# Modulated hybrid layer with gated recurrence and sixteen routed experts

A Trainium2 kernel in Tile, and a series of changes to it. Each change is traced through the code, then its result is given.

The kernel normalizes and modulates the rows, runs a recurrent branch and a spatial gating branch, adds the residual, and then sends 128 rows to each of sixteen experts. Expert weights arrive as 2048-column units in twelve `raw` slots; `presplit` turns each unit into a `hi` part on ScalarE and a `lo` part on the engine it is given, and `up` and `down` multiply the parts on TensorE. PSUM tiles share the tag `bk`, one bank each. Under `tc.manual_schedule()` each engine keeps the order in which the code writes its instructions. Waits between engines are generated from recorded reads and writes, and a slot is released after every access of the tile that holds it.

## The inputs

The reference program's inputs, by name, type and shape:

~~~text
x: float32 [1, 1024, 1024]
c: float32 [1, 1024]
ctx: float32 [1, 256, 1024]
c_ctx: float32 [1024]
w_mod: float32 [1, 1024, 6144]
b_mod: float32 [1, 6144]
norm1_g: float32 [1, 1024]
norm2_g: float32 [1, 1024]
w_in: float32 [1, 1024, 2048]
sgu_g: float32 [1, 512]
sgu_w: float32 [1, 4, 128, 128]
sgu_b: float32 [1, 4, 128]
conv_w: float32 [1, 4, 512]
conv_b: float32 [1, 512]
rg_wa: float32 [1, 2, 8, 64, 64]
rg_ba: float32 [1, 2, 512]
rg_wi: float32 [1, 2, 8, 64, 64]
rg_bi: float32 [1, 2, 512]
rg_lam: float32 [1, 2, 512]
w_out: float32 [1, 1024, 1024]
w_router: float32 [1, 1024, 16]
w1: float32 [1, 16, 1024, 2048]
w3: float32 [1, 16, 1024, 2048]
w2: float32 [1, 16, 2048, 1024]
final_g: float32 [1024]
~~~

## The kernel

This version passes the check below. Parts that the changes do not touch are left out, as marked.

~~~python
from contextlib import ExitStack
import concourse.bass as bass
import concourse.tile as tile
from concourse import mybir
from concourse._compat import with_exitstack
F32 = mybir.dt.float32
F32R = mybir.dt.float32r
BF = mybir.dt.bfloat16
I32 = mybir.dt.int32
AF = mybir.ActivationFunctionType
OP = mybir.AluOpType
AX = mybir.AxisListType
S = 1024
D = 1024
CTX = 256
NE = 16
FE = 2048
P = 128
CAP = 128
EPS = 1e-6
RAW = 12
LA = 2
class Two:
    def __init__(self, tiles, n):
        self.tiles, self.n = tiles, n
    def __getitem__(self, ix):
        i = ix[1]
        if isinstance(i, slice):
            h = i.start // self.n
            assert (i.stop - 1) // self.n == h
            i = slice(i.start - h * self.n, i.stop - h * self.n)
        else:
            h, i = divmod(i, self.n)
        return self.tiles[h][(ix[0], i) + tuple(ix[2:])]
@with_exitstack
def hybrid_layer(ctx, tc, x, c, ctxt, c_ctx, w_mod, b_mod, norm1_g, norm2_g, w_in, sgu_g, sgu_w,
                 sgu_b, conv_w, conv_b, rg_wa, rg_ba, rg_wi, rg_bi, rg_lam, w_out, w_router,
                 w1, w3, w2, final_g, out):
    nc = tc.nc
    V, A, PE, G = nc.vector, nc.scalar, nc.tensor, nc.gpsimd
    x = x[0]
    ctxt = ctxt[0]
    out = out[0]
    w_mod, w_in, w_out, w_router = w_mod[0], w_in[0], w_out[0], w_router[0]
    w1, w3, w2 = w1[0], w3[0], w2[0]
    con = ctx.enter_context(tc.tile_pool(name="con", bufs=1))
    rawp = ctx.enter_context(tc.tile_pool(name="raw", bufs=RAW))
    psp = ctx.enter_context(tc.tile_pool(name="ps", bufs=8, space=bass.MemoryType.PSUM))
    drp = ctx.enter_context(tc.tile_pool(name="dr", bufs=1, space=bass.MemoryType.DRAM))
    ctx.enter_context(tc.manual_schedule())
    x2d = drp.tile([S, D], F32, name="x2d")
    hx2d = drp.tile([S, D], F32, name="hx2d")
    def bank(shape, name):
        return psp.tile(shape, F32, name=name, tag="bk")
    def raw(shape, dt, name):
        return rawp.tile(shape, dt, name=name, tag="raw")
    def raw2(shape, dt, name):
        n = shape[1] // 2
        return Two([raw([shape[0], n] + shape[2:], dt, name) for _ in range(2)], n)
    units, ready, pieces = [], {}, []
    nsplit, nused = [0], [0]
    def load_next(n=1, queue=nc.sync):
        for _ in range(n):
            which, w, e, u = pieces.pop(0)
            q, h = divmod(u, 2)
            r = 4096 // w.shape[2]
            t = raw([P, 2048], F32, "raw")
            src = w[e, q * P * r:(q + 1) * P * r, :].rearrange("(p k) f -> p (k f)", p=P)
            queue.dma_start(t, src[:, h * 2048:(h + 1) * 2048])
            units.append(((which, e, u), t))
    def plan(which, w, e):
        pieces.extend((which, w, e, u) for u in range(8))
    def load(which, w, e):
        plan(which, w, e)
        while pieces:
            load_next()
    def presplit(n, eng, pool=None):
        while nsplit[0] < min(len(units), n):
            s = units[nsplit[0]][1]
            hi = (pool or sp).tile([P, 2048], F32R, name="hi")
            lo = (pool or sp).tile([P, 2048], F32R, name="lo")
            A.activation(hi, s, AF.Copy)
            eng.tensor_tensor(lo, s, hi, op=OP.subtract)
            ready[nsplit[0]] = (hi, lo)
            nsplit[0] += 1
    def unit(key):
        n = nused[0]
        nused[0] += 1
        assert units[n][0] == key
        presplit(max(n + 1 + LA, min(n + 3 + LA, 8)), V)
        return ready.pop(n)
    plan("1", w1, 0)
    plan("3", w3, 0)
    ph1 = ExitStack()
    wbs, bps, p0s = ExitStack(), ExitStack(), ExitStack()
    wb = wbs.enter_context(tc.tile_pool(name="wb", bufs=2, side="right"))
    bp = bps.enter_context(tc.tile_pool(name="bp", bufs=1, side="right"))
    p0 = p0s.enter_context(tc.tile_pool(name="p0", bufs=1, side="right"))
    prm = p0.tile([72, P], F32, name="prm")
    prm2 = p0.tile([56, P], F32, name="prm2")
    nc.sync.dma_start(prm[0:8], c.rearrange("o (k p) -> (o k) p", p=P))
    A.dma_start(prm[8:16], c_ctx.rearrange("(k p) -> k p", p=P))
    A.dma_start(prm[16:64], b_mod.rearrange("o (k p) -> (o k) p", p=P))
    A.dma_start(prm[64:72], norm1_g.rearrange("o (k p) -> (o k) p", p=P))
    wcols = [1024, 1280, 0, 256, 1536, 1792]
    wraw = {}
    def wblk(n):
        if n // 2 not in wraw:
            t = wb.tile([P, 8, 2 * P], F32, name="wraw")
            col = wcols[n // 2]
            nc.sync.dma_start(t, w_in[:, col:col + 2 * P].rearrange("(k p) f -> p k f", p=P))
            wraw[n // 2] = t
        return wraw[n // 2][:, :, (n % 2) * P:(n % 2 + 1) * P]
    wm0 = {}
    ctx_sb = p0.tile([P, 2, D], F32, name="ctx_sb")
# ... lines 116 to 126 left out
    jp = con.tile([P, P], I32, name="jp")
    G.iota(jp, pattern=[[1, P]], base=0, channel_multiplier=-1)
    ident = con.tile([P, P], F32, name="ident")
    V.tensor_scalar(ident, jp, 0.0, None, op0=OP.is_equal)
    iota_s = con.tile([P, P], F32, name="iota_s")
    G.iota(iota_s, pattern=[[1, P]], base=0, channel_multiplier=0,
           allow_small_or_imprecise_dtypes=True)
    tv = con.tile([P, 8, NE, 2], F32, name="tv")
# ... lines 135 to 144 left out
    ones = con.tile([P, 2], F32, name="ones")
    V.memset(ones, 1.0)
    pos = con.tile([P, 8, NE], F32, name="pos")
    epst = con.tile([P, 1], F32, name="epst")
    V.memset(epst, EPS)
    stat = con.tile([P, 3, 10], F32, name="stat")
    prmT = con.tile([P, P], F32, name="prmT")
    cc = p0.tile([P, 16], F32, name="cc")
    pp = bank([P, P], "pp")
    PE.transpose(pp[:, :16], prm[:16], ident[:16, :16])
    V.tensor_copy(cc, pp[:, :16])
    def rstd(dst, ssq, m, n, gap=lambda: None):
        V.tensor_scalar(m, ssq, 1.0 / n, EPS, op0=OP.mult, op1=OP.add)
        A.activation(dst, m, AF.Ln)
        A.activation(dst, dst, AF.Exp, scale=-0.5)
        gap()
        V.tensor_mul(m, m, dst)
        gap()
        V.tensor_mul(m, m, dst)
        gap()
        V.tensor_scalar(m, m, -0.5, 1.5, op0=OP.mult, op1=OP.add)
        gap()
        V.tensor_mul(dst, dst, m)
    cs = con.tile([P, 8, 2], F32, name="cs")
    sc = p0.tile([P, 16], F32, name="sc")
# ... lines 170 to 174 left out
    cs4 = p0.tile([P, 8, 4], F32R, name="cs4")
    V.tensor_copy(cs4[:, :, 0:2], cs)
    V.tensor_sub(cs4[:, :, 2:4], cs, cs4[:, :, 0:2])
    mrow = p0.tile([4, 2048], F32, name="mrow")
    junk = p0.tile([P, D], F32, name="junk")
    def row_sq(v, o):
        A.activation(junk, v, AF.Square, accum_out=stat[:, 0, o:o + 1])
    def row_ln(o, n):
        G.tensor_scalar(stat[:, 1, o:o + n], stat[:, 0, o:o + n], 1.0 / D, EPS, op0=OP.mult, op1=OP.add)
        A.activation(stat[:, 2, o:o + n], stat[:, 1, o:o + n], AF.Ln)
        A.activation(stat[:, 2, o:o + n], stat[:, 2, o:o + n], AF.Exp, scale=-0.5)
    def row_nr(o, n):
        m, r = stat[:, 1, o:o + n], stat[:, 2, o:o + n]
        G.tensor_tensor(m, m, r, op=OP.mult)
        G.tensor_tensor(m, m, r, op=OP.mult)
        G.tensor_scalar(m, m, -0.5, 1.5, op0=OP.mult, op1=OP.add)
        G.tensor_tensor(r, r, m, op=OP.mult)
    def row_nrm(v, o):
        V.tensor_scalar(v, v, stat[:, 2, o:o + 1], None, op0=OP.mult)
    lam = prmT[:, 72:80]
    lt = p0.tile([P, 4, 8], F32, name="lt")
    c8 = con.tile([P, 2, 8], F32, name="c8")
# ... lines 197 to 214 left out
    def wsplit(n, eng=V):
        t = wblk(n)
        hi = wb.tile([P, 8, P], F32R, name="wh")
        lo = wb.tile([P, 8, P], F32R, name="wl")
        A.activation(hi, t, AF.Copy)
        eng.tensor_tensor(lo, t, hi, op=OP.subtract)
        return hi, lo
    pm = [bank([4, 512], "pm") for _ in range(4)]
    ctr = []
    def ctx_t(kp):
        p = bank([P, 2, CTX], "tp")
        for j in range(2):
            k = 2 * kp + j
            for t in range(2):
                PE.transpose(p[:, j, t * P:(t + 1) * P], ctx_sb[:, t, k * P:(k + 1) * P], ident)
        ctr.append(p)
    for k in range(8):
        hi = p0.tile([P, 2048], F32R, name="mhi", bufs=2)
        lo = p0.tile([P, 2048], F32R, name="mlo", bufs=2)
        for c0, n_ in (((0, 4),) if k < 7 else ((0, 1), (1, 1), (2, 1), (3, 1))):
            sl = slice(c0 * 512, (c0 + n_) * 512)
            A.activation(hi[:, sl], wm0[k][:, sl], AF.Copy)
# ... lines 237 to 255 left out
    for n in range(4):
        (A.copy if n % 2 else V.tensor_copy)(mrow[:, n * 512:(n + 1) * 512], pm[n])
    w_ = [wsplit(0), wsplit(1, G)]
    pt = bank([P, 16, 4], "pmt")
    for j in range(16):
        PE.transpose(pt[:, j], mrow[:, j * P:(j + 1) * P], ident[:4, :4])
    ctx_t(3)
    modc = con.tile([P, 16, 2], F32, name="modc")
    V.tensor_tensor(modc, pt[:, :, 0:2], prmT[:, 16:32].unsqueeze(2).to_broadcast([P, 16, 2]), op=OP.add)
    V.tensor_tensor(modc, pt[:, :, 2:4], modc, op=OP.add)
    A1 = con.tile([P, 8, 2], F32, name="A1")
    V.scalar_tensor_tensor(A1, modc[:, 8:16, :], 1.0,
# ... lines 268 to 274 left out
    NR = 6
    ring0 = p0.tile([P, NR, 512], F32, name="mt")
    later, nring = [], [0]
    def drain(n):
        while len(later) > n:
            later.pop(0)()
    def modsplit(srcs, k, s, hi, lo):
        w = 512 // len(srcs)
        n = nring[0]
        t = ring0[:, n % NR]
        for j, src in enumerate(srcs):
            d, sc_, sh_ = t[:, j * w:(j + 1) * w], A1[:, k + j, s:s + 1], sh1[:, k + j, s:s + 1]
            if n in (8, 9, 10, 11, 15, 19):
                A.activation(d, src, AF.Identity, bias=sh_, scale=sc_)
            else:
                V.tensor_scalar(d, src, sc_, sh_, op0=OP.mult, op1=OP.add)
        A.activation(hi, t, AF.Copy)
        if n % 4 == 1 and n > 3:
            G.tensor_tensor(lo, t, hi, op=OP.subtract)
        else:
            later.append(lambda: V.tensor_sub(lo, t, hi))
        nring[0] += 1
        drain(1)
    def cm_mm(p, w, act):
        for k in range(8):
            PE.matmul(p, w[0][:, k], act[0][:, k], start=(k == 0), stop=False)
            PE.matmul(p, w[1][:, k], act[0][:, k], start=False, stop=False)
            PE.matmul(p, w[0][:, k], act[1][:, k], start=False, stop=(k == 7))
    XX, XBT, GS, UU = {}, {}, {}, {}
    mcol = con.tile([P, 4, 8], F32, name="mcol")
    todo = [(g, k) for g in (0, 2, 1, 3) for k in range(8)]
    nload, ndone = [0], [0]
    def mod_load():
        n = nload[0]
        if n < len(todo):
            g, k = todo[n]
            nc.sync.dma_start(ring[:, n % 3], w_mod[k * P:(k + 1) * P, (2 + g) * D:(3 + g) * D])
            nload[0] += 1
    def mod_rows(cnt=1):
        for _ in range(cnt):
# ... lines 315 to 317 left out
            if k == 0:
                V.tensor_scalar(macc, row, cs[:, k, 0:1], None, op0=OP.mult)
            else:
                V.scalar_tensor_tensor(macc, row, cs[:, k, 0:1], macc, op0=OP.mult, op1=OP.add)
            ndone[0] += 1
            mod_load()
    def mod_cols():
        g = todo[ndone[0] - 1][0]
        p = bank([P, 8, 2], "pm")
        for j in range(8):
            PE.matmul(p[:, j], ring[:, 3, j * P:(j + 1) * P], ones, start=True, stop=True)
        V.tensor_tensor(mcol[:, g], p[:, :, 0], prmT[:, 32 + 8 * g:40 + 8 * g], op=OP.add)
    def xx_mm(b, part, w):
        p = bank([P, 512], "px")
        if part == 0:
            p = p[:, :CTX]
        cm_mm(p, w, (hcT, hxT.get(0), hxT.get(1))[part])
        XX[b, part] = p
    xp = [bank([P, 2, CTX], "px")]
    XX[0, 0], XX[1, 0] = xp[0][:, 0], xp[0][:, 1]
    for hf in range(2):
        hxT[hf] = (raw2([P, 8, 512], F32R, "hxh"), raw2([P, 8, 512], F32R, "hxl"))
    tsrc = {}
    def t_step(u):
        if u < 4:
            tsrc[u] = ctr[u]
            return
        hf, k = divmod(u - 4, 8)
        tsrc[u] = bank([P, 512], "tp")
        for t in range(4):
            PE.transpose(tsrc[u][:, t * P:(t + 1) * P], xh[hf][:, t, k * P:(k + 1) * P], ident)
    def m_step(u):
        p = tsrc.pop(u)
        if u < 4:
            modsplit([p[:, 0], p[:, 1]], 2 * u, 1, hcT[0][:, 2 * u:2 * u + 2].rearrange("p a b -> p (a b)"),
                     hcT[1][:, 2 * u:2 * u + 2].rearrange("p a b -> p (a b)"))
        else:
            hf, k = divmod(u - 4, 8)
            modsplit([p], k, 0, hxT[hf][0][:, k], hxT[hf][1][:, k])
    def x_step(u, n):
        hf, k = divmod(u - 4, 8)
        if u < 4:
            ks, act, p = (2 * u, 2 * u + 1), hcT, xp[0][:, n]
        else:
            if k == 0:
                XX[n, 1 + hf] = bank([P, 512], "px")
# ... lines 364 to 369 left out
    def sq(t):
        row_sq(xh[t // 4][:, t % 4], t)
    def nrm(*ts):
        for t in ts:
            row_nrm(xh[t // 4][:, t % 4], t)
    def ln(o, n):
        row_ln(o, n)
        row_nr(o, n)
    def lam_all():
        pp = bank([P, 56], "pp")
        PE.transpose(pp, prm2, ident[:56, :56])
        V.tensor_copy(prmT[:, 72:], pp)
        lam_consts()
    sq(0)
    sq(1)
    ln(0, 2)
    after = {1: lambda: (sq(2), sq(3), nrm(0, 1)), 2: lambda: ln(2, 2), 3: lambda: nrm(2, 3),
             4: lambda: sq(4), 5: lambda: sq(5), 6: lambda: sq(6), 7: lambda: (sq(7), ln(4, 4)),
             8: lambda: nrm(4), 9: lambda: (nrm(5), lam_all()), 10: lambda: nrm(6), 11: lambda: nrm(7)}
    done = [0, 0]
    def x_steps(*upto):
        for n in range(2):
            while done[n] <= upto[n]:
                x_step(done[n], n)
                done[n] += 1
    for u in range(20):
        t_step(u)
        m_step(u)
        after.get(u, lambda: None)()
        x_steps(u - 1 if u < 5 else u - 3, -1 if u < 4 else 3 if u < 7 else u - 3 if u < 15 else max(12, u - 8))
    drain(0)
    x_steps(19, 0)
    wu = wsplit(4)
    x_steps(0, 19)
    p0s.close()
    pu = ph1.enter_context(tc.tile_pool(name="pu", bufs=1))
    uT = pu.tile([P, 4, S], F32, name="uT")
    hs = raw2([P, 4, S], F32, "hs")
    gts = ExitStack()
    gp = gts.enter_context(tc.tile_pool(name="gp", bufs=1, side="right"))
    gwh = gp.tile([P, 4, P], F32R, name="gwh")
    gwl = gp.tile([P, 4, P], F32R, name="gwl")
    G.memset(gwh.bitcast(F32), 0.0)
    G.memset(gwl.bitcast(F32), 0.0)
    XB = CTX + S
    gwr = {}
    def load_gw(b):
        t = gp.tile([P, 2, 2, 64], F32, name="gwr", bufs=2)
        for ty, src in enumerate((rg_wa, rg_wi)):
            for hh in range(2):
                nc.sync.dma_start(t[hh * 64:(hh + 1) * 64, ty], src[0, :, 2 * b + hh].rearrange("d i j -> i d j"))
        gwr[b] = t
    def conv(b, part):
        p = XX.pop((b, part))
        if part == 0:
            XBT[b] = gp.tile([P, XB], F32, name="xb", bufs=2)
# ... lines 426 to 430 left out
        def cw(j):
            return prmT[:, 104 + 4 * j + b:105 + 4 * j + b]
# ... lines 433 to 439 left out
    XS = {}
    def xb_split(b):
        xb = XBT[b]
        xbh = bp.tile([P, XB], F32R, name="xbh", tag="bh")
        xbl = bp.tile([P, XB], F32R, name="xbl", tag="bl")
        A.activation(xbh, xb, AF.Copy)
        V.tensor_sub(xbl, xb, xbh)
        XS[b] = (xbh, xbl)
    def gw_split(b):
        gr_ = gwr.pop(b)
        for hh in range(2):
            pr_ = slice(hh * 64, (hh + 1) * 64)
            s_ = gr_[pr_].rearrange("p a c j -> p (a c) j")
            A.activation(gwh[pr_, :, pr_], s_, AF.Copy)
            V.tensor_sub(gwl[pr_, :, pr_], s_, gwh[pr_, :, pr_])
    def gates_a(b):
        xb = XBT.pop(b)
        xbh, xbl = XS.pop(b)
        r = gp.tile([P, 2, XB], F32, name="gr")
        i = gp.tile([P, 2, XB], F32, name="gi")
        t = gp.tile([P, 2, XB], F32, name="gt")
        def mm(p, m, s0, n):
            PE.matmul(p, gwh[:, m], xbh[:, s0:s0 + n], start=True, stop=False)
            PE.matmul(p, gwl[:, m], xbh[:, s0:s0 + n], start=False, stop=False)
            PE.matmul(p, gwh[:, m], xbl[:, s0:s0 + n], start=False, stop=True)
# ... lines 465 to 478 left out
        for dr in range(2):
            j = 4 * dr + b
            q = bp.tile([P, XB], F32, name="gq", tag="bh")
# ... lines 482 to 485 left out
    def gates_sqrt(b):
        t = GS[b][2]
        if b < 3:
            gw_split(b + 1)
        A.activation(t[:, 0], t[:, 0], AF.Sqrt)
        if b < 3:
            xb_split(b + 1)
        A.activation(t[:, 1], t[:, 1], AF.Sqrt)
# ... lines 494 to 502 left out
    def cm_block(n, w):
        UU[n] = [bank([P, 512], "pu") for _ in range(2)]
        for hf in range(2):
            cm_mm(UU[n][hf], w, hxT[hf])
    def u_evac(b):
        p = UU.pop(4 + b)
        for hf in range(2):
            A.activation(uT[:, b, hf * 512:(hf + 1) * 512], p[hf], AF.Copy)
    def load_wv(h):
        t = wb.tile([P, 8, 2 * P], F32, name="wvr", tag="wraw")
        nc.sync.dma_start(t, w_in[:, 512 + h * 256:768 + h * 256].rearrange("(k p) f -> p k f", p=P))
        return t
# ... lines 515 to 564 left out
    pr = ph1.enter_context(tc.tile_pool(name="pr", bufs=1))
    recT = [pr.tile([P, 4, S], F32R, name=n) for n in ("rech", "recl")]
    wvs = ExitStack()
    wvp = wvs.enter_context(tc.tile_pool(name="wvp", bufs=1, side="right"))
    wv = {}
    def split_wv(h, t):
        if h == 0:
            hi = wvp.tile([P, 8, 2 * P], F32R, name="wvh")
            lo = wvp.tile([P, 8, 2 * P], F32R, name="wvl")
# ... lines 574 to 577 left out
        else:
            wv[h] = []
            for k in range(0, 8, 4):
                hi = wb.tile([P, 4, 2 * P], F32R, name="wvh1", tag="wh")
                lo = wb.tile([P, 4, 2 * P], F32R, name="wvl1", tag="wl")
# ... lines 583 to 585 left out
    GG = {}
    def g_gelu(b, hf):
        t = pr.tile([P, 512], F32, name="gg", bufs=2)
        A.activation(t, UU[8 + b][hf], AF.Gelu_apprx_tanh)
        (V if hf else G).tensor_tensor(t, t, hs[:, b, hf * 512:(hf + 1) * 512], op=OP.mult)
        GG[b, hf] = t
    def g_split(b, hf):
        t = GG.pop((b, hf))
        sl = slice(hf * 512, (hf + 1) * 512)
        A.activation(recT[0][:, b, sl], t, AF.Copy)
        V.tensor_sub(recT[1][:, b, sl], t, recT[0][:, b, sl])
# ... lines 597 to 605 left out
    def row_bcast(dst, col):
        for h in range(2):
            p = bank([P, 512], "rb")
            for j in range(4):
                PE.transpose(p[:, j * P:(j + 1) * P],
                             col[:, 4 * h + j:4 * h + j + 1].to_broadcast([P, P]), ident)
            A.activation(dst[h] if isinstance(dst, list) else dst[:, h * 512:(h + 1) * 512], p, AF.Copy)
# ... lines 613 to 615 left out
    g1row = [wvp.tile([P, 512], F32, name=f"g1row{n}") for n in range(2)]
# ... lines 617 to 620 left out
    pv = ph1.enter_context(tc.tile_pool(name="pv", bufs=1))
    vst = pv.tile([P, 3, 32], F32, name="vst")
    PV = {}
# ... lines 624 to 634 left out
    def v_evac(t):
        p = PV.pop(t)
        A.activation(gv[:, t], p, AF.Gelu_apprx_tanh)
        junk = psp.tile([P, 512], F32, name="junk2", tag="bk")
        for h in range(4):
            A.activation(junk[:, h * P:(h + 1) * P], gv[:, t, h * P:(h + 1) * P], AF.Square,
                         accum_out=vst[:, 0, 4 * t + h:4 * t + h + 1])
    def v_norm(h):
        rstd(vst[:, 2, 16 * h:16 * h + 16], vst[:, 0, 16 * h:16 * h + 16], vst[:, 1, 16 * h:16 * h + 16], P)
        for t in range(4 * h, 4 * h + 4):
            g3 = gv[:, t].rearrange("p (h c) -> p h c", h=4)
            V.tensor_tensor(g3, g3, vst[:, 2, 4 * t:4 * t + 4].unsqueeze(2).to_broadcast([P, 4, P]),
                            op=OP.mult)
    SPA = {}
    def spatial_mm(t):
        SPA[t] = p = bank([P, 4, P], "ss")
        for h in range(4):
            PE.matmul(p[:, h], gv[:, t, h * P:(h + 1) * P], wsT[:, h], start=True, stop=True)
    def spatial_ew(t, eng=None):
        p = SPA.pop(t)
        for h in range(4):
            V.scalar_tensor_tensor(gv[:, t, h * P:(h + 1) * P], p[:, h], prmT[:, 124 + h:125 + h],
                                   brow[:, h], op0=OP.mult, op1=OP.add)
        (eng or G).tensor_tensor(uT[:, :, t * P:(t + 1) * P], uT[:, :, t * P:(t + 1) * P],
                        gv[:, t].rearrange("p (h c) -> p h c", h=4), op=OP.mult)
    YH = {}
    def y_split(t):
        yh = pe_.tile([P, 4, P], F32R, name="yh", bufs=2)
        yl = pe_.tile([P, 4, P], F32R, name="yl", bufs=2)
        A.activation(yh, uT[:, :, t * P:(t + 1) * P], AF.Copy)
        (G if t else V).tensor_tensor(yl, uT[:, :, t * P:(t + 1) * P], yh, op=OP.subtract)
        YH[t] = (yh, yl)
    wo = {}
    def load_wo(h):
        return [(k, load_wo2(h, k)) for k in (0, 2)]
    def load_wo2(h, k):
        t = wb.tile([P, 2, D], F32, name="wor", tag="wraw")
        nc.sync.dma_start(t, w_out[h * 512 + k * P:h * 512 + (k + 2) * P].rearrange("(k p) f -> p k f", p=P))
        return t
    def scale_wo(h, ts):
        for k, t in ts:
            for n in range(2):
                v = t[:, :, n * 512:(n + 1) * 512]
                G.tensor_tensor(v, v, g1row[n][:, None, :].to_broadcast([P, 2, 512]), op=OP.mult)
    def split_wo(h, ts):
        wo[h] = (raw2([P, 4, D], F32R, "woh"), raw2([P, 4, D], F32R, "wol"))
        hi, lo = wo[h]
        for k0, t in ts:
            for k in range(2):
                A.activation(hi[:, k0 + k], t[:, k], AF.Copy)
                V.tensor_sub(lo[:, k0 + k], t[:, k], hi[:, k0 + k])
    wsr = wb.tile([P, 4, P], F32, name="wsr", tag="wraw")
# ... lines 687 to 696 left out
    wsT, brow = [pr.tile([P, 512], F32, name="gg", bufs=2).rearrange("p (h q) -> p h q", h=4) for _ in range(2)]
    nc.sync.dma_start(brow.rearrange("p a b -> p (a b)"),
                      bass.AP(tensor=sgu_b.tensor, offset=sgu_b.offset, ap=[[0, P], [1, 512]]))
    p = bank([P, 4, P], "ws")
    for h in range(4):
# ... lines 702 to 730 left out
    split_wo(0, wor0)
    wvs.close()
    wbs.close()
    pes = ExitStack()
    pe_ = pes.enter_context(tc.tile_pool(name="pe", bufs=1, side="right"))
    y_split(0)
# ... lines 737 to 740 left out
    A2 = pe_.tile([P, D], F32, name="A2row")
    SH2 = pe_.tile([P, D], F32, name="SH2row")
    a2c = pe_.tile([P, 8], F32, name="a2c")
    wr = pe_.tile([P, 8, NE], F32, name="wr")
# ... lines 745 to 747 left out
    def x_load(t):
        XR[t] = pe_.tile([P, D], F32, name="xr", bufs=2)
        nc.sync.dma_start(XR[t], x[t * P:(t + 1) * P])
    x_load(0)
    x_load(1)
    load_next(2)
    affs = tv[:, :, :, 1]
    ss = pe_.tile([P, 8, 8], F32, name="ss8")
    groups = ((0,), (1, 2), (3, 4), (5,), (6,), (7,))
    WS, SS = [[pe_.tile([P, 64], F32, name=f"{c_}{i}") for i in range(2)] for c_ in "WS"]
    for w in WS:
        G.memset(w, 0.0)
    WS, SS = [[v_[i % 2][:64 * len(g_)] for i, g_ in enumerate(groups)] for v_ in (WS, SS)]
    tri = pe_.tile([P, P], BF, name="tri")
    V.tensor_scalar(tri, jp, 0.0, None, op0=OP.is_gt)
    oneb = pe_.tile([P, P], BF, name="oneb")
    G.memset(oneb, 1.0)
    pre = [pe_.tile([P, 2, 12, NE], BF, name=f"pre{i}") for i in range(4)]
    for v in pre:
        G.memset(v, 0.0)
    def out_mm(t, h, ks=range(4), ns=(0, 1)):
        ts = slice(t * P, (t + 1) * P)
        if t not in PW:
            PW[t] = [bank([P, 512], "pw") for _ in range(2)]
        yh, yl = (recT[0][:, :, ts], recT[1][:, :, ts]) if h else YH[t]
        pw = PW[t]
        wh, wl = wo[h]
        for k in ks:
# ... lines 776 to 780 left out
            for n in ns:
                PE.matmul(pw[n], yl[:, k], wh[:, k, n * 512:(n + 1) * 512], start=False, stop=en)
    fills = []
    fills2, done2 = [], [0]
    def fill(n=1):
        for _ in range(n):
            if fills and not callable(fills[0]) and done2[0] >= fills[0]:
                fills.pop(0)
            if fills and callable(fills[0]):
                fills.pop(0)()
            if fills2:
                fills2.pop(0)()
                done2[0] += 1
    def wait2():
        fills.append(done2[0] + len(fills2))
    def res_add(t, n):
        xr = XR[t][:, n * 512:(n + 1) * 512]
        V.tensor_add(xr, PW[t][n], xr)
    def qkp(v, q0, nq):
        return v[:, q0 * 256:(q0 + nq) * 256].rearrange("t (q k p) -> t q p k", q=nq, k=2)
    def qpk(v, q0, nq):
        return v[:, q0 * 256:(q0 + nq) * 256].rearrange("t (q p k) -> t q p k", q=nq, k=2)
    def scaled(dst, v, q0, nq):
        G.tensor_tensor(qkp(dst, q0, nq), qpk(v, q0, nq), qpk(A2, q0, nq), op=OP.mult)
    def norm2_a(t):
# ... lines 806 to 808 left out
        TM[t] = pe_.tile([P, D], F32, name="tm")
        scaled(TM[t], xr, 0, 4)
        nc.sync.dma_start(x2d[t * P:(t + 1) * P], xr)
        H2[t] = pe_.tile([P, D], F32, name="hx2", bufs=2)
        A.activation(H2[t], xr, AF.Square, accum_out=ss[:, t, 0:1])
    def norm2_b(t):
        hx2 = H2[t]
        tm = TM.pop(t)
        rstd(ss[:, t, 1:2], ss[:, t, 0:1], ss[:, t, 2:3], D, fill)
        fill()
        V.scalar_tensor_tensor(hx2, tm, ss[:, t, 1:2], SH2, op0=OP.mult, op1=OP.add)
        nc.sync.dma_start(hx2d[t * P:(t + 1) * P], hx2)
    HT, PL = {}, {}
    def router_t(t, hs=(0, 1)):
        hx2 = H2[t]
        if t not in HT:
            HT[t] = pe_.tile([P, 8, P], F32, name="hxT2")
        for h in hs:
            p = bank([P, 4, P], "ht")
            for k in range(4):
                PE.transpose(p[:, k], hx2[:, (4 * h + k) * P:(4 * h + k + 1) * P], ident)
            A.activation(HT[t][:, 4 * h:4 * h + 4], p, AF.Copy)
    def router_mm(t):
        hT = HT.pop(t)
        PL[t] = pl = bank([P, NE], "pl")
        for k in range(8):
            PE.matmul(pl, hT[:, k], wr[:, k], start=(k == 0), stop=(k == 7))
    def router_sm(t):
        pl = PL.pop(t)
        V.tensor_reduce(ss[:, t, 4:5], pl, axis=AX.X, op=OP.max, negate=True)
        ex = pe_.tile([P, NE], F32, name="ex", bufs=2)
        A.activation(ex, pl, AF.Exp, bias=ss[:, t, 4:5], accum_out=ss[:, t, 5:6])
        fill()
        V.reciprocal(ss[:, t, 6:7], ss[:, t, 5:6])
        fill()
        V.tensor_scalar(affs[:, t], ex, ss[:, t, 6:7], None, op0=OP.mult)
    def router_w(t):
        pt = bank([NE, P], "pt")
        PE.transpose(pt, affs[:, t], ident)
        i = [t in g_ for g_ in groups].index(True)
        w, st = WS[i], 32 * len(groups[i])
        o = 32 * (t - groups[i][0])
        for h in range(2):
            A.activation(w[o + st * h:o + st * h + NE], pt[:, h * 64:(h + 1) * 64], AF.Copy)
    def bt(n, f):
        nm = "bt" if f is fills else "bt2"
        return pe_.tile([n, CAP], F32, name=nm, bufs=3)
    def q_bitonic(n, v, dst, f=fills):
        h = CAP // 2
        while h:
            o = dst if h == 1 else bt(n, f)
            def step(o=o, v=v, h=h):
                a = v.rearrange("p (n two h) -> p n two h", two=2, h=h)
                b = o.rearrange("p (n two h) -> p n two h", two=2, h=h)
                V.tensor_tensor(b[:, :, 0], a[:, :, 0], a[:, :, 1], op=OP.max)
                V.tensor_tensor(b[:, :, 1], a[:, :, 0], a[:, :, 1], op=OP.min)
            f.append(step)
            v = o
            h //= 2
    def q_sort(i, dst, f=fills):
        s, w = SS[i], WS[i]
        n = s.shape[0] // 2
        for r in range(0, 64, 8):
            f.append(lambda r=r: V.max(s[:, r:r + 8], w))
            if r + 8 < 64:
                f.append(lambda r=r: V.match_replace(w, s[:, r:r + 8], w, -1.0))
        c_ = pe_.tile([n, CAP], F32, name="bc" if f is fills else "bc2")
        def join():
            V.tensor_copy(c_[:, 64:][:, ::-1], s[n:])
            V.tensor_copy(c_[:, :64], s[:n])
        f.append(join)
        q_bitonic(n, c_, dst, f)
    def q_fold(s, dst):
        z = pe_.tile([32, CAP], F32, name="bz")
        m = bt(32, fills)
        fills.append(lambda: V.tensor_copy(z[:, ::-1], s[32:64]))
        fills.append(lambda: V.tensor_tensor(m, s[:32], z, op=OP.max))
        q_bitonic(32, m, dst)
    def q_merge(a, b, dst, f=fills):
        m = bt(32, f)
        f.append(lambda: V.tensor_tensor(m, a, b[:, ::-1], op=OP.max))
        q_bitonic(32, m, dst, f)
    LP = pe_.tile([64, CAP], F32, name="LP")
    LS = [pe_.tile([32, CAP], F32, name=f"LS{i}") for i in range(2)]
    L1, L3, L4, L5 = [pe_.tile([32, CAP], F32, name=f"L{i}") for i in (1, 3, 4, 5)]
# ... lines 894 to 900 left out
    tm = pe_.tile([P, D], F32, name="tm")
    row_bcast(tm, mcol[:, 1])
    V.tensor_copy(qkp(SH2, 0, 4), qpk(tm, 0, 4))
    fgc = con.tile([P, 8], F32, name="fgc")
    fgr = pe_.tile([8, P], F32, name="fgr", tag="bc")
# ... lines 906 to 941 left out
    xr, hx2, tm = XR[7], pe_.tile([P, D], F32, name="hx2", bufs=2), pe_.tile([P, D], F32, name="tm")
# ... lines 943 to 971 left out
    fill(1)
    ph1.close()
    tvr = ctx.enter_context(tc.tile_pool(name="tvp", bufs=1)).tile([P, 8, NE, 4], F32R, name="tvr")
    sp = ctx.enter_context(tc.tile_pool(name="sp", bufs=LA + 1))
# ... lines 976 to 984 left out
    fill(2)
    V.reciprocal(rs, rs)
    fill(1)
    for h in range(2):
        sl = slice(h * 512, (h + 1) * 512)
        V.scalar_tensor_tensor(hx2[:, sl], tm[:, sl], rs, SH2[:, sl], op0=OP.mult, op1=OP.add)
        router_t(7, (h,))
    nc.sync.dma_start(hx2d[7 * P:], hx2)
    load_next(2)
    presplit(1, G)
    router_mm(7)
    fill(12)
    router_sm(7)
    router_w(7)
    A.activation(tvr[:, :, :, 1], affs, AF.Copy)
    for i in (0, 3):
        A.activation(tvr[:, :, :, i], tv[:, :, :, 0], AF.Copy)
    assert not fills
    q_sort(5, L5)
    while fills or fills2:
        fill()
    presplit(2, G)
    m = bt(32, fills)
    V.tensor_tensor(m, LS[0], L5[:, ::-1], op=OP.max)
    T = pe_.tile([32, 1], F32, name="T")
    V.tensor_reduce(T, m, axis=AX.X, op=OP.min)
    V.tensor_sub(tvr[:, :, :, 2], affs, tvr[:, :, :, 1])
    pb = bank([P, 32], "pb")
    PE.transpose(pb, T.to_broadcast([32, P]), ident[:32, :32])
    tbb = pb[:, None, :NE].to_broadcast([P, 8, NE])
    ge = pe_.tile([P, 2, 8, NE], F32, name="ge")
    V.tensor_tensor(pre[0][:, 0, 4:], affs, tbb, op=OP.is_gt)
    V.tensor_tensor(pre[0][:, 1, 4:], affs, tbb, op=OP.is_equal)
    for i in range(3):
        V.tensor_add(pre[i + 1][:, :, 4:], pre[i][:, :, 4:], pre[i][:, :, 4 - 2 ** i:12 - 2 ** i])
    pg = bank([P, 8, NE], "pg")
    PE.matmul(pg, tri, pre[0][:, 0, 4:], start=True, stop=False)
    PE.matmul(pg, oneb, pre[3][:, 0, 3:11], start=False, stop=True)
    pq = bank([P, 8, NE], "pq")
    PE.matmul(pq, tri, pre[0][:, 1, 4:], start=True, stop=False)
    PE.matmul(pq, oneb, pre[3][:, 1, 3:11], start=False, stop=False)
    PE.matmul(pq, oneb, pre[3][:, 0, 11:12].to_broadcast([P, 8, NE]), start=False, stop=True)
    gt, eq = ge[:, 0], ge[:, 1]
    FAR = 4096.0
    V.scalar_tensor_tensor(gt, pg, -FAR, pre[0][:, 0, 4:], op0=OP.add, op1=OP.mult)
    V.scalar_tensor_tensor(eq, pq, -FAR, pre[0][:, 1, 4:], op0=OP.add, op1=OP.mult)
    V.scalar_tensor_tensor(pos, gt, FAR, eq, op0=OP.add, op1=OP.add)
    presplit(3, G)
    pes.close()
    mp = ctx.enter_context(tc.tile_pool(name="mp", bufs=1))
    sxs = ExitStack()
    sx = sxs.enter_context(tc.tile_pool(name="sx", bufs=2))
    xe, ix, xT, sg, hT = {}, {}, {}, {}, {}
    OH = {}
    def route_oh(e):
        oh = mp.tile([P, 8, P], F32R, name="oh", tag="xe", bufs=2)
        V.tensor_tensor(oh, iota_s[:, None, :].to_broadcast([P, 8, P]),
                        pos[:, :, e:e + 1].to_broadcast([P, 8, P]), op=OP.is_equal)
        OH[e] = oh
    def route(e):
        oh = OH.pop(e)
        p = bank([P, 4], "pr")
        for t in range(8):
            PE.matmul(p, oh[:, t], tvr[:, t, e, :], start=(t == 0), stop=(t == 7))
        i = mp.tile([P, 1], I32, name="ix", bufs=4)
        g = mp.tile([P, 1], F32, name="gate", bufs=4)
        V.tensor_copy(i, p[:, 0:1])
        V.tensor_reduce(g, p[:, 1:3], axis=AX.X, op=OP.add)
        if e == NE - 1:
            V.tensor_copy(ixf, p[:, 0:1])
        ix[e] = (i, g)
        xe[e] = mp.tile([P, D], F32, name="xe", bufs=2)
        G.indirect_dma_start(out=xe[e], out_offset=None, in_=hx2d,
                             in_offset=bass.IndirectOffsetOnAxis(ap=i[:, :1], axis=0))
    def transpose_x(e):
        pool = mb if e % 2 else mp
        hi = pool.tile([P, 8, P], F32R, name="xth")
        lo = pool.tile([P, 8, P], F32R, name="xtl")
        for h in range(2):
            p = bank([P, 4, P], "xp")
            for k in range(4):
                PE.transpose(p[:, k], xe[e][:, (4 * h + k) * P:(4 * h + k + 1) * P], ident)
            A.activation(hi[:, 4 * h:4 * h + 4], p, AF.Copy)
            V.tensor_sub(lo[:, 4 * h:4 * h + 4], p, hi[:, 4 * h:4 * h + 4])
        xT[e] = (hi, lo)
    def up(which, e, mid):
        pt = [bank([P, 512], "h" + which) for _ in range(4)]
        hi, lo = xT[e]
        for k in range(8):
            wh, wl = unit((which, e, k))
            for bs in (((0, 1), (2, 3)) if k == 0 else ((0, 1, 2, 3),)):
                for b in bs:
                    PE.matmul(pt[b], hi[:, k], wh[:, b * 512:(b + 1) * 512], start=(k == 0), stop=False)
                for b in bs:
                    PE.matmul(pt[b], hi[:, k], wl[:, b * 512:(b + 1) * 512], start=False, stop=False)
                for b in bs:
                    PE.matmul(pt[b], lo[:, k], wh[:, b * 512:(b + 1) * 512], start=False, stop=(k == 7))
            if k in mid:
                mid[k]()
        return pt
    def silu(e, pt):
        sg[e] = []
        for b in range(4):
            s = mb.tile([P, 4, P], F32, name="sg", bufs=4)
            A.activation(s.rearrange("t j p -> t p j"), pt[b].rearrange("t (p j) -> t p j", j=4), AF.Silu)
            sg[e].append(s)
    def hidden(e, pt):
        for b in range(4):
            s = sg[e][b]
            V.tensor_mul(s, s, pt[b].rearrange("t (p j) -> t j p", j=4))
    def transpose_h(e, bs):
        for b in bs:
            p = bank([P, 4, P], "hp")
            for j in range(4):
                PE.transpose(p[:, j], sg[e][b][:, j], ident)
            hi = mb.tile([P, 4, P], F32R, name="hth", bufs=4)
            lo = mb.tile([P, 4, P], F32R, name="htl", bufs=4)
            A.activation(hi, p, AF.Copy)
            V.tensor_sub(lo, p, hi)
            hT[e, b] = (hi, lo)
    def down(e, mid={}):
        pt = [bank([P, 512], "ye") for _ in range(2)]
        for u in range(8):
            wh, wl = unit(("2", e, u))
            hi, lo = hT[e, u // 2]
            for j2 in range(2):
                j = (u % 2) * 2 + j2
                st_, en = (u == 0 and j2 == 0), (u == 7 and j2 == 1)
                for n in range(2):
                    PE.matmul(pt[n], hi[:, j], wh[:, j2 * 1024 + n * 512:j2 * 1024 + n * 512 + 512],
                              start=st_, stop=False)
                for n in range(2):
                    PE.matmul(pt[n], hi[:, j], wl[:, j2 * 1024 + n * 512:j2 * 1024 + n * 512 + 512],
                              start=False, stop=False)
                for n in range(2):
                    PE.matmul(pt[n], lo[:, j], wh[:, j2 * 1024 + n * 512:j2 * 1024 + n * 512 + 512],
                              start=False, stop=en)
            if u in mid:
                mid[u]()
        ye = mb.tile([P, D], F32, name="ye")
        i, g = ix[e]
        for n in range(2):
            V.scalar_tensor_tensor(ye[:, n * 512:(n + 1) * 512], pt[n], g, g2row[:, n * 512:(n + 1) * 512],
                                   op0=OP.mult, op1=OP.mult)
        if e + 1 < NE:
            G.indirect_dma_start(out=x2d, out_offset=bass.IndirectOffsetOnAxis(ap=i[:, :1], axis=0),
                                 in_=ye, in_offset=None, compute_op=OP.add)
        return ye
    load_next(2)
    route_oh(0)
    route(0)
    load_next(1, G)
    while pieces:
        load_next()
    presplit(4, V, sx)
    route_oh(1)
    presplit(5, V, sx)
    g2row = mp.tile([P, D], F32, name="g2row")
    row_bcast(g2row, mcol[:, 3])
    transpose_x(0)
    p1 = up("1", 0, {1: lambda: route(1)})
    sxs.close()
    mb = ctx.enter_context(tc.tile_pool(name="mb", bufs=1))
    silu(0, p1)
    ixf = mp.tile([P, 1], F32, name="ixf")
    for e in range(NE):
        nxt = e + 1 < NE
        if nxt:
            load("1", w1, e + 1)
        if e < NE - 2:
            load("2", w2, e)
        if nxt:
# ... lines 1157 to 1161 left out
        mid = {}
        if nxt:
            mid[2] = lambda: transpose_x(e + 1)
        if e + 2 < NE:
            mid[3] = lambda: route_oh(e + 2)
            mid[6] = lambda: route(e + 2)
        if nxt:
            hidden(e, up("3", e, mid))
            p1 = up("1", e + 1, {2: lambda: transpose_h(e, (0, 1)), 4: lambda: transpose_h(e, (2, 3))})
            silu(e + 1, p1)
            if e + 2 < NE:
                down(e)
        else:
            A.preload_act_table_set("sqrt_and_others")
            iw = mp.tile([P, S], F32, name="iw", tag="xe", bufs=2)
            G.iota(iw, pattern=[[1, S]], base=0, channel_multiplier=0, allow_small_or_imprecise_dtypes=True)
            ohT = mp.tile([P, S], F32R, name="ohT", tag="xth")
            V.tensor_scalar(ohT, iw, ixf, None, op0=OP.is_equal)
            fg = mp.tile([P, D], F32, name="fg", tag="xe", bufs=2)
            row_bcast(fg, fgc)
            hidden(e, up("3", e, mid))
            down(e - 1, {u: lambda b=b: transpose_h(e, (b,)) for b, u in enumerate((1, 3, 5, 7))})
    xf = [raw2([P, 4, D], F32, "xf") for _ in range(2)]
    fs = mp.tile([P, 3, 8], F32, name="fs")
    for q in range(4):
        nc.sync.dma_start(xf[q // 2][:, q % 2 * 2:q % 2 * 2 + 2],
                          x2d[q * 256:(q + 1) * 256].rearrange("(t p) d -> p t d", p=P))
    ye = down(NE - 1)
    yh = mb.tile([P, D], F32R, name="yh", tag="xth")
    yl = mb.tile([P, D], F32R, name="yl", tag="xtl")
# ... lines 1192 to 1195 left out
    FP, XS = {}, {}
# ... lines 1197 to 1208 left out
    def residual(t):
        v = xf[t // 4][:, t % 4]
        for n in range(2):
            V.tensor_add(v[:, n * 512:(n + 1) * 512], v[:, n * 512:(n + 1) * 512], FP[t][n])
        XS[t] = [v]
    fo = {}
    def square(t):
        if t not in fo:
            fo[t] = raw([P, 2, D], F32, "fo")
        w = D // len(XS[t])
        for n, v in enumerate(XS[t]):
            A.activation(fo[t][:, 1, n * w:(n + 1) * w], v, AF.Square, accum_out=fs[:, n, t:t + 1])
        m = epst
# ... lines 1222 to 1225 left out
    GM = set()
    def gains(t):
        fo[t] = raw([P, 2, D], F32, "fo")
        G.tensor_tensor(fo[t][:, 0], XS[t][0], fg, op=OP.mult)
        GM.add(t)
    def finish(t):
        o, r = fo[t][:, 0], fs[:, 2, t:t + 1]
        V.reciprocal(r, r)
        w = D // len(XS[t])
        for n, v in enumerate(XS[t]):
            sl = slice(n * w, (n + 1) * w)
            if t in GM:
                V.tensor_scalar(o, o, r, None, op0=OP.mult)
            else:
                V.scalar_tensor_tensor(o[:, sl], v, r, fg[:, sl], op0=OP.mult, op1=OP.mult)
        nc.sync.dma_start(out[t * P:(t + 1) * P], o)
# ... lines 1242 to 1271 left out
_INS = ['x', 'c', 'ctx', 'c_ctx', 'w_mod', 'b_mod', 'norm1_g', 'norm2_g', 'w_in', 'sgu_g', 'sgu_w',
        'sgu_b', 'conv_w', 'conv_b', 'rg_wa', 'rg_ba', 'rg_wi', 'rg_bi', 'rg_lam', 'w_out', 'w_router',
        'w1', 'w3', 'w2', 'final_g']
_OUTS = [((1, 1024, 1024), 'float32')]
def kernel(**inputs):
# ... lines 1277 to 1283 left out
    for name in _INS:
        a = _np.ascontiguousarray(inputs[name])
        arrays[f"in_{name}_dram"] = a
        args.append(nc.dram_tensor(f"in_{name}_dram", a.shape, _mybir.dt.from_np(a.dtype),
                                   kind="ExternalInput").ap())
    for i, (shape, dtype) in enumerate(_OUTS):
        dt = _mybir.dt.from_np(_np.dtype(dtype))
        args.append(nc.dram_tensor(f"out_{i}_dram", shape, dt, kind="ExternalOutput").ap())
# ... lines 1292 to 1294 left out
    got = tuple(r.results[0][f"out_{i}_dram"] for i in range(len(_OUTS)))
    return got[0]
~~~

## The check

Each version is built for the chip and then run in the instruction-level simulator with its race detector on. The run must end, and the outputs must be finite and agree with the reference within bounds. A version can fail by a data race (a PSUM bank conflict among them), a semaphore race, a deadlock, NaN or inf, wrong values, a read of memory that it has not written, or a refusal by the build. The simulator fills memory that was never written with NaN and refuses most reads of bytes that still belong to an earlier tile. Tile gives a tile its slot at its first write; tiles of one tag take their slots in the order in which the code first writes them, while other ready work may be reordered; a deadlock over slots is found when the kernel is built.

## Change 1, to the kernel above

~~~diff
--- before.py
+++ after.py
@@ -45,13 +45,15 @@
     w1, w3, w2 = w1[0], w3[0], w2[0]
     con = ctx.enter_context(tc.tile_pool(name="con", bufs=1))
     rawp = ctx.enter_context(tc.tile_pool(name="raw", bufs=RAW))
-    psp = ctx.enter_context(tc.tile_pool(name="ps", bufs=8, space=bass.MemoryType.PSUM))
+    pss = ExitStack()
+    psp = pss.enter_context(tc.tile_pool(name="ps", bufs=8, space=bass.MemoryType.PSUM))
     drp = ctx.enter_context(tc.tile_pool(name="dr", bufs=1, space=bass.MemoryType.DRAM))
     ctx.enter_context(tc.manual_schedule())
     x2d = drp.tile([S, D], F32, name="x2d")
     hx2d = drp.tile([S, D], F32, name="hx2d")
-    def bank(shape, name):
-        return psp.tile(shape, F32, name=name, tag="bk")
+    banks = [psp, psp]
+    def bank(shape, name, small=0):
+        return banks[small].tile(shape, F32, name=name, tag="bk")
     def raw(shape, dt, name):
         return rawp.tile(shape, dt, name=name, tag="raw")
     def raw2(shape, dt, name):
@@ -93,6 +95,8 @@
     plan("3", w3, 0)
     ph1 = ExitStack()
     wbs, bps, p0s = ExitStack(), ExitStack(), ExitStack()
+    edge = wbs.enter_context(tc.tile_pool(name="edge", bufs=1, side="right"))
+    edge.tile([P, 56], F32, name="edge_pad")
     wb = wbs.enter_context(tc.tile_pool(name="wb", bufs=2, side="right"))
     bp = bps.enter_context(tc.tile_pool(name="bp", bufs=1, side="right"))
     p0 = p0s.enter_context(tc.tile_pool(name="p0", bufs=1, side="right"))
@@ -991,7 +995,7 @@
         router_t(7, (h,))
     nc.sync.dma_start(hx2d[7 * P:], hx2)
     load_next(2)
-    presplit(1, G)
+    presplit(1, V)
     router_mm(7)
     fill(12)
     router_sm(7)
@@ -1001,14 +1005,13 @@
         A.activation(tvr[:, :, :, i], tv[:, :, :, 0], AF.Copy)
     assert not fills
     q_sort(5, L5)
+    fills.insert(8, lambda: V.tensor_sub(tvr[:, :, :, 2], affs, tvr[:, :, :, 1]))
     while fills or fills2:
         fill()
-    presplit(2, G)
     m = bt(32, fills)
     V.tensor_tensor(m, LS[0], L5[:, ::-1], op=OP.max)
     T = pe_.tile([32, 1], F32, name="T")
     V.tensor_reduce(T, m, axis=AX.X, op=OP.min)
-    V.tensor_sub(tvr[:, :, :, 2], affs, tvr[:, :, :, 1])
     pb = bank([P, 32], "pb")
     PE.transpose(pb, T.to_broadcast([32, P]), ident[:32, :32])
     tbb = pb[:, None, :NE].to_broadcast([P, 8, NE])
@@ -1029,7 +1032,6 @@
     V.scalar_tensor_tensor(gt, pg, -FAR, pre[0][:, 0, 4:], op0=OP.add, op1=OP.mult)
     V.scalar_tensor_tensor(eq, pq, -FAR, pre[0][:, 1, 4:], op0=OP.add, op1=OP.mult)
     V.scalar_tensor_tensor(pos, gt, FAR, eq, op0=OP.add, op1=OP.add)
-    presplit(3, G)
     pes.close()
     mp = ctx.enter_context(tc.tile_pool(name="mp", bufs=1))
     sxs = ExitStack()
@@ -1043,7 +1045,7 @@
         OH[e] = oh
     def route(e):
         oh = OH.pop(e)
-        p = bank([P, 4], "pr")
+        p = bank([P, 4], "pr", 1)
         for t in range(8):
             PE.matmul(p, oh[:, t], tvr[:, t, e, :], start=(t == 0), stop=(t == 7))
         i = mp.tile([P, 1], I32, name="ix", bufs=4)
@@ -1061,7 +1063,7 @@
         hi = pool.tile([P, 8, P], F32R, name="xth")
         lo = pool.tile([P, 8, P], F32R, name="xtl")
         for h in range(2):
-            p = bank([P, 4, P], "xp")
+            p = bank([P, 4, P], "xp", 1)
             for k in range(4):
                 PE.transpose(p[:, k], xe[e][:, (4 * h + k) * P:(4 * h + k + 1) * P], ident)
             A.activation(hi[:, 4 * h:4 * h + 4], p, AF.Copy)
@@ -1082,19 +1084,20 @@
             if k in mid:
                 mid[k]()
         return pt
+    def silu1(e, pt, b):
+        s = mb.tile([P, 4, P], F32, name="sg", bufs=4)
+        A.activation(s.rearrange("t j p -> t p j"), pt[b].rearrange("t (p j) -> t p j", j=4), AF.Silu)
+        sg.setdefault(e, []).append(s)
     def silu(e, pt):
-        sg[e] = []
         for b in range(4):
-            s = mb.tile([P, 4, P], F32, name="sg", bufs=4)
-            A.activation(s.rearrange("t j p -> t p j"), pt[b].rearrange("t (p j) -> t p j", j=4), AF.Silu)
-            sg[e].append(s)
+            silu1(e, pt, b)
     def hidden(e, pt):
         for b in range(4):
             s = sg[e][b]
             V.tensor_mul(s, s, pt[b].rearrange("t (p j) -> t j p", j=4))
     def transpose_h(e, bs):
         for b in bs:
-            p = bank([P, 4, P], "hp")
+            p = bank([P, 4, P], "hp", 1)
             for j in range(4):
                 PE.transpose(p[:, j], sg[e][b][:, j], ident)
             hi = mb.tile([P, 4, P], F32R, name="hth", bufs=4)
@@ -1136,14 +1139,21 @@
     load_next(1, G)
     while pieces:
         load_next()
+    presplit(3, V)
+    route_oh(1)
     presplit(4, V, sx)
-    route_oh(1)
     presplit(5, V, sx)
+    pss.close()
+    for i, n in enumerate((6, 2)):
+        banks[i] = ctx.enter_context(tc.tile_pool(name=f"ps{n}", bufs=n, space=bass.MemoryType.PSUM,
+                                                  reuse_waits="tile"))
     g2row = mp.tile([P, D], F32, name="g2row")
     row_bcast(g2row, mcol[:, 3])
     transpose_x(0)
     p1 = up("1", 0, {1: lambda: route(1)})
     sxs.close()
+    gap = ctx.enter_context(tc.tile_pool(name="gap", bufs=1))
+    gap.tile([P, 32], F32, name="gap_pad")
     mb = ctx.enter_context(tc.tile_pool(name="mb", bufs=1))
     silu(0, p1)
     ixf = mp.tile([P, 1], F32, name="ixf")
@@ -1168,9 +1178,10 @@
         if nxt:
             hidden(e, up("3", e, mid))
             p1 = up("1", e + 1, {2: lambda: transpose_h(e, (0, 1)), 4: lambda: transpose_h(e, (2, 3))})
-            silu(e + 1, p1)
             if e + 2 < NE:
-                down(e)
+                down(e, {u: lambda b=b: silu1(e + 1, p1, b) for b, u in enumerate((0, 2, 4, 6))})
+            else:
+                silu(e + 1, p1)
         else:
             A.preload_act_table_set("sqrt_and_others")
             iw = mp.tile([P, S], F32, name="iw", tag="xe", bufs=2)
~~~

The change replaces the eight-bank PSUM pool with pools of six and two before the expert loop, moves the early `presplit` calls and the `tvr` subtraction, spreads `silu1` through `down`, and adds two pads. Two things are to be checked: whether `ps6` can hold `p1` and the `ye` banks until `silu1` reads them, and whether `sp` and `sx` have slots for every split before `up` reads.

`ps6` has six slots of tag `bk`. `up("1", e + 1)` takes four for `p1`, while its `hp` tiles go to `ps2`, whose `hp`, `xp` and `pr` tiles are each read in the function that takes them. `down` then takes two for `ye`, and its `mid` there calls only `silu1`, which takes no bank. Four and two are six. Earlier occupants have readers written before: `hidden` reads the `"3"` banks and `V.scalar_tensor_tensor` reads the previous `ye`. `silu1` at `u` 0, 2, 4 and 6 has read all of `p1` before the next `up("3", e, mid)` asks for four, and its `sg` slots were last read by `transpose_h`.

`presplit(1, V)` puts unit 0 and `presplit(3, V)` puts units 1 and 2 in the `LA + 1` = 3 slots of `sp`. Units 3 and 4 fill the two of `sx`. `unit` asks for unit 5 at `k` = 1, which takes unit 0's slot after the `k` = 0 matmuls; units 6 and 7 follow units 1 and 2 likewise.

The `tvr` subtraction runs in the `while fills or fills2:` loop, after column 1's write and before `route(0)`.

Verdict: it passes the check.

Result: the version passed the check.

## Change 2, on top of change 1

~~~diff
--- before.py
+++ after.py
@@ -95,8 +95,6 @@
     plan("3", w3, 0)
     ph1 = ExitStack()
     wbs, bps, p0s = ExitStack(), ExitStack(), ExitStack()
-    edge = wbs.enter_context(tc.tile_pool(name="edge", bufs=1, side="right"))
-    edge.tile([P, 56], F32, name="edge_pad")
     wb = wbs.enter_context(tc.tile_pool(name="wb", bufs=2, side="right"))
     bp = bps.enter_context(tc.tile_pool(name="bp", bufs=1, side="right"))
     p0 = p0s.enter_context(tc.tile_pool(name="p0", bufs=1, side="right"))
@@ -1139,9 +1137,8 @@
     load_next(1, G)
     while pieces:
         load_next()
-    presplit(3, V)
+    presplit(4, V, sx)
     route_oh(1)
-    presplit(4, V, sx)
     presplit(5, V, sx)
     pss.close()
     for i, n in enumerate((6, 2)):
@@ -1152,8 +1149,6 @@
     transpose_x(0)
     p1 = up("1", 0, {1: lambda: route(1)})
     sxs.close()
-    gap = ctx.enter_context(tc.tile_pool(name="gap", bufs=1))
-    gap.tile([P, 32], F32, name="gap_pad")
     mb = ctx.enter_context(tc.tile_pool(name="mb", bufs=1))
     silu(0, p1)
     ixf = mp.tile([P, 1], F32, name="ixf")
~~~

The change removes both pad pools and the `presplit(3, V)` call, and puts `presplit(4, V, sx)` ahead of `route_oh(1)`. Two things are to be checked: whether `mb`, now placed without `gap`, waits for the last readers of the `sx` bytes it takes over, and whether the units that `presplit` places in `sx` before the first `up` fit its two slots per tag.

`sx` holds two slots each of `hi` and `lo` at 8 KiB, 32 KiB per partition, and `gap` held 128 bytes, so `mb` took over `sx` bytes in the version it starts from too. `sxs.close()` stands after `up("1", 0, ...)`, and a first write in `mb` waits for the release of the tiles beneath it, which depends on all their readers. That place holds.

`presplit(1, V)` leaves `nsplit[0]` at 1. `presplit(4, V, sx)` therefore splits units 1, 2 and 3, all in `sx`, where each tag has two slots; two slots of `sp` stay empty. Units 1 and 2 take both. Unit 3's `A.activation(hi, s, AF.Copy)` waits for one.

Those slots are released by the matmuls of `up` at `k` = 1 and 2. The matmuls read `xT[0]`, which `transpose_x(0)` writes with an `A.activation` behind unit 3's on ScalarE, whose written order `tc.manual_schedule()` keeps. The circle is closed. Sixteen units share `RAW = 12` slots: units 3 to 14 hold them, so unit 15's load waits for unit 3's split as well.

Verdict: it deadlocks.

Result: the version deadlocked.

~~~text
DeadlockException: Deadlock detected!
Tile hi_3917 (needed by I-3919, InstActivation from kernel.py::84) is waiting for a slot of tag 'hi' (without tag= or offset=, a tile's tag is its name) of pool 'sx' (bufs=2); all of that tag's slots are held by hi_3909, hi_3913.
Tile raw_3907 (needed by I-3908, InstDMACopy from kernel.py::71) is waiting for a slot of tag 'raw' (without tag= or offset=, a tile's tag is its name) of pool 'raw' (bufs=12); all of that tag's slots are held by raw_3309, raw_3564, raw_3566, raw_3568, raw_3570, raw_3677, raw_3679, raw_3722, raw_3724, raw_3882, raw_3884, raw_3905.
If the tiles on a line above must be live at the same time, raise bufs= for their tag or give some of them another tag.
  line 1298, in kernel: with _tile.TileContext(nc) as tc:
~~~

## Change 3, on top of change 1

~~~diff
--- before.py
+++ after.py
@@ -95,8 +95,6 @@
     plan("3", w3, 0)
     ph1 = ExitStack()
     wbs, bps, p0s = ExitStack(), ExitStack(), ExitStack()
-    edge = wbs.enter_context(tc.tile_pool(name="edge", bufs=1, side="right"))
-    edge.tile([P, 56], F32, name="edge_pad")
     wb = wbs.enter_context(tc.tile_pool(name="wb", bufs=2, side="right"))
     bp = bps.enter_context(tc.tile_pool(name="bp", bufs=1, side="right"))
     p0 = p0s.enter_context(tc.tile_pool(name="p0", bufs=1, side="right"))
@@ -995,7 +993,7 @@
         router_t(7, (h,))
     nc.sync.dma_start(hx2d[7 * P:], hx2)
     load_next(2)
-    presplit(1, V)
+    presplit(1, G)
     router_mm(7)
     fill(12)
     router_sm(7)
@@ -1005,9 +1003,9 @@
         A.activation(tvr[:, :, :, i], tv[:, :, :, 0], AF.Copy)
     assert not fills
     q_sort(5, L5)
-    fills.insert(8, lambda: V.tensor_sub(tvr[:, :, :, 2], affs, tvr[:, :, :, 1]))
     while fills or fills2:
         fill()
+    presplit(2, G)
     m = bt(32, fills)
     V.tensor_tensor(m, LS[0], L5[:, ::-1], op=OP.max)
     T = pe_.tile([32, 1], F32, name="T")
@@ -1152,8 +1150,6 @@
     transpose_x(0)
     p1 = up("1", 0, {1: lambda: route(1)})
     sxs.close()
-    gap = ctx.enter_context(tc.tile_pool(name="gap", bufs=1))
-    gap.tile([P, 32], F32, name="gap_pad")
     mb = ctx.enter_context(tc.tile_pool(name="mb", bufs=1))
     silu(0, p1)
     ixf = mp.tile([P, 1], F32, name="ixf")
~~~

The change removes both pad pools, returns the first two `presplit` calls to GpSimd before the threshold step, and takes the `tensor_sub` lambda out of `fills`. Two things are to be checked: whether the units split ahead of the first `up` fit the slots of `sp` and `sx`, and whether every column of `tvr` that `route` multiplies is written before `route` runs.

`presplit(1, G)` and `presplit(2, G)` put units 0 and 1 in `sp`, and the kept `presplit(3, V)` adds unit 2, which makes the `LA + 1` = 3 slots full. `presplit(4, V, sx)` and `presplit(5, V, sx)` put units 3 and 4 in the two slots of `sx`. Unit 5 is asked for at `k` = 1 of `up`, after the matmuls that release unit 0. The splits fit.

`route` multiplies `tvr[:, t, e, :]`, four columns. Column 1 is written by `A.activation(tvr[:, :, :, 1], affs, AF.Copy)`, and columns 0 and 3 by the loop over `(0, 3)`. Column 2 is the remainder of `affs` after column 1, so it can only be formed after that copy; the deleted lambda was the statement that did so.

`tvp` is opened after `ph1.close()` gives back `pu`, whose first tile is `uT`. The 2 KiB of `tvr` lie on the 16 KiB of `uT`, and column 2 still belongs to it when `route(0)` reads. The simulator refuses that read. On a chip the stale value would enter the gate through `p[:, 1:3]`.

Verdict: it reads memory that it has not written, or goes out of bounds.

Result: the version read memory that it had not written, or went out of bounds.

~~~text
RuntimeError: Attempt to read data for sbuf tensor tvr_3671 (id: 331) accessed memory that's potentially conflicting with
  - uT_714 (line 408, id: 77)
~~~

## Change 4, on top of change 1

~~~diff
--- before.py
+++ after.py
@@ -95,8 +95,6 @@
     plan("3", w3, 0)
     ph1 = ExitStack()
     wbs, bps, p0s = ExitStack(), ExitStack(), ExitStack()
-    edge = wbs.enter_context(tc.tile_pool(name="edge", bufs=1, side="right"))
-    edge.tile([P, 56], F32, name="edge_pad")
     wb = wbs.enter_context(tc.tile_pool(name="wb", bufs=2, side="right"))
     bp = bps.enter_context(tc.tile_pool(name="bp", bufs=1, side="right"))
     p0 = p0s.enter_context(tc.tile_pool(name="p0", bufs=1, side="right"))
@@ -1045,7 +1043,7 @@
         OH[e] = oh
     def route(e):
         oh = OH.pop(e)
-        p = bank([P, 4], "pr", 1)
+        p = bank([P, 4], "pr")
         for t in range(8):
             PE.matmul(p, oh[:, t], tvr[:, t, e, :], start=(t == 0), stop=(t == 7))
         i = mp.tile([P, 1], I32, name="ix", bufs=4)
@@ -1063,7 +1061,7 @@
         hi = pool.tile([P, 8, P], F32R, name="xth")
         lo = pool.tile([P, 8, P], F32R, name="xtl")
         for h in range(2):
-            p = bank([P, 4, P], "xp", 1)
+            p = bank([P, 4, P], "xp")
             for k in range(4):
                 PE.transpose(p[:, k], xe[e][:, (4 * h + k) * P:(4 * h + k + 1) * P], ident)
             A.activation(hi[:, 4 * h:4 * h + 4], p, AF.Copy)
@@ -1152,8 +1150,6 @@
     transpose_x(0)
     p1 = up("1", 0, {1: lambda: route(1)})
     sxs.close()
-    gap = ctx.enter_context(tc.tile_pool(name="gap", bufs=1))
-    gap.tile([P, 32], F32, name="gap_pad")
     mb = ctx.enter_context(tc.tile_pool(name="mb", bufs=1))
     silu(0, p1)
     ixf = mp.tile([P, 1], F32, name="ixf")
~~~

The change removes both pad pools and takes the `pr` and `xp` banks from the six-bank pool, leaving only `hp` in the two-bank pool. Two things are to be checked: whether `xp` and `pr` can get slots in `ps6` while `up` holds four accumulating banks, and whether `mb`, placed without `gap`, waits for the last readers of `sx`.

`up("3", e, mid)` holds four of the six slots of `ps6`. The slots of the previous `p1` and `ye` have readers written earlier: `silu1`, in `silu` or inside `down`, and `V.scalar_tensor_tensor` after the loop in `down`. At `k` = 2 `transpose_x(e + 1)` takes the two remaining slots for `xp`, and its own `A.activation` and `V.tensor_sub` read them. At `k` = 6 `route(e + 2)` takes one for `pr`, behind those readers. `hidden` frees the four before `up("1", e + 1)`, and `down` then needs four for `p1` and two for `ye`, which is six. In the first `up`, `route(1)` at `k` = 1 adds one bank to four.

`gap` held 32 floats, 128 bytes per partition, and `sx` spans 32 KiB, so `mb` lay over `sx` with the gap too. The last readers of `sx` are the matmuls of units 3 and 4, at `k` = 3 and 4 of `up("1", 0, ...)`, written before `sxs.close()`. A first write in `mb`, such as that of `sg`, waits for the release of the tiles under it, which depends on those matmuls.

Verdict: it passes the check.

Result: the version passed the check.

## Change 5, on top of change 4

~~~diff
--- before.py
+++ after.py
@@ -45,15 +45,13 @@
     w1, w3, w2 = w1[0], w3[0], w2[0]
     con = ctx.enter_context(tc.tile_pool(name="con", bufs=1))
     rawp = ctx.enter_context(tc.tile_pool(name="raw", bufs=RAW))
-    pss = ExitStack()
-    psp = pss.enter_context(tc.tile_pool(name="ps", bufs=8, space=bass.MemoryType.PSUM))
+    psp = ctx.enter_context(tc.tile_pool(name="ps", bufs=8, space=bass.MemoryType.PSUM))
     drp = ctx.enter_context(tc.tile_pool(name="dr", bufs=1, space=bass.MemoryType.DRAM))
     ctx.enter_context(tc.manual_schedule())
     x2d = drp.tile([S, D], F32, name="x2d")
     hx2d = drp.tile([S, D], F32, name="hx2d")
-    banks = [psp, psp]
-    def bank(shape, name, small=0):
-        return banks[small].tile(shape, F32, name=name, tag="bk")
+    def bank(shape, name):
+        return psp.tile(shape, F32, name=name, tag="bk")
     def raw(shape, dt, name):
         return rawp.tile(shape, dt, name=name, tag="raw")
     def raw2(shape, dt, name):
@@ -1095,7 +1093,7 @@
             V.tensor_mul(s, s, pt[b].rearrange("t (p j) -> t j p", j=4))
     def transpose_h(e, bs):
         for b in bs:
-            p = bank([P, 4, P], "hp", 1)
+            p = bank([P, 4, P], "hp")
             for j in range(4):
                 PE.transpose(p[:, j], sg[e][b][:, j], ident)
             hi = mb.tile([P, 4, P], F32R, name="hth", bufs=4)
@@ -1137,14 +1135,9 @@
     load_next(1, G)
     while pieces:
         load_next()
-    presplit(3, V)
+    presplit(4, V, sx)
     route_oh(1)
-    presplit(4, V, sx)
     presplit(5, V, sx)
-    pss.close()
-    for i, n in enumerate((6, 2)):
-        banks[i] = ctx.enter_context(tc.tile_pool(name=f"ps{n}", bufs=n, space=bass.MemoryType.PSUM,
-                                                  reuse_waits="tile"))
     g2row = mp.tile([P, D], F32, name="g2row")
     row_bcast(g2row, mcol[:, 3])
     transpose_x(0)
~~~

The change returns all PSUM tiles to one eight-bank `psp`, removes `presplit(3, V)`, and puts `presplit(4, V, sx)` ahead of `route_oh(1)`. Two things are to be checked: whether the units that `presplit` places in `sx` before the first `up` fit its two slots per tag, and whether `psp` has banks for `hp` and `ye` while `p1` waits for `silu1` inside `down`.

`presplit(1, V)` has split unit 0 into `sp`, so `nsplit[0]` is 1 when `presplit(4, V, sx)` runs. It splits units 1, 2 and 3, and `sx` has two slots of tag `hi`. Units 1 and 2 take them, and unit 3's `A.activation(hi, s, AF.Copy)` waits. Unit 1's slot comes free after the matmuls of `up` at `k` = 1, and unit 2's after `k` = 2. Both sets read `xT[0]`, whose `hi` part `transpose_x(0)` writes by `A.activation`. That instruction stands behind unit 3's on ScalarE, whose written order `tc.manual_schedule()` keeps, so slot, matmul and activation wait for one another.

The loads join the wait. Two `plan` calls make sixteen pieces for `RAW = 12` slots; with units 0, 1 and 2 split, units 3 to 14 hold all twelve. Unit 15 waits for unit 3's raw tile, which the stalled split would free.

`psp` has eight banks. `down` needs two for `ye` beside four for `p1`, and the `hp` tiles in `up("1", e + 1)` are read by `transpose_h` itself. The banks suffice, yet the schedule stops before the expert loop.

Verdict: it deadlocks.

Result: the version deadlocked.

~~~text
DeadlockException: Deadlock detected!
Tile hi_3917 (needed by I-3919, InstActivation from kernel.py::82) is waiting for a slot of tag 'hi' (without tag= or offset=, a tile's tag is its name) of pool 'sx' (bufs=2); all of that tag's slots are held by hi_3909, hi_3913.
Tile raw_3907 (needed by I-3908, InstDMACopy from kernel.py::69) is waiting for a slot of tag 'raw' (without tag= or offset=, a tile's tag is its name) of pool 'raw' (bufs=12); all of that tag's slots are held by raw_3309, raw_3564, raw_3566, raw_3568, raw_3570, raw_3677, raw_3679, raw_3722, raw_3724, raw_3882, raw_3884, raw_3905.
If the tiles on a line above must be live at the same time, raise bufs= for their tag or give some of them another tag.
  line 1292, in kernel: with _tile.TileContext(nc) as tc:
~~~
